# A change to a kernel

A Trainium2 kernel in raw Bass. Each change is traced through the code before it is run; then its result is given, and at the end why.

## The inputs

From the reference program:

~~~python
D_MODEL = 1024
BATCH = 1
SEQ = 512
DEPTH = 2
N_MIXERS = 2
EPS = 1e-6
A_EXPAND = 2
A_WIDTH = A_EXPAND * D_MODEL
A_CHUNK = 128
A_HEADS = 16
A_HEAD_DIM = A_WIDTH // A_HEADS
B_GROUPS = ((128, 1), (512, 4), (2048, 16))
B_N_GROUPS = len(B_GROUPS)
B_HEADS = 16
B_HEAD_DIM = 64
B_WIDTH = B_HEADS * B_HEAD_DIM
B_QKV = B_N_GROUPS * 3 * B_WIDTH
B_TOTAL_HEADS = B_N_GROUPS * B_HEADS
REL_BUCKETS = 32
REL_EXACT = 8
REL_MAX_DISTANCE = 1024
N_A_LAYERS = (DEPTH + 1) // 2
N_B_LAYERS = DEPTH // 2
NEG_INF = -1e30
N_MEM = 256
N_A_LAYERS_2 = DEPTH // 2
N_B_LAYERS_2 = DEPTH - N_A_LAYERS_2
QBLOCK = 128
TOK_HEADS = 12
HEAD_DIM = 64
MEM_HEADS = 4
MEM_HEAD_DIM = 64
TOK_WIDTH = TOK_HEADS * HEAD_DIM
MEM_WIDTH = MEM_HEADS * MEM_HEAD_DIM
MIX_WIDTH = TOK_WIDTH + MEM_WIDTH
MLA_Q_RANK = 256
MLA_KV_RANK = 128
MLA_NOPE = 64
MLA_ROPE = 32
MLA_V = HEAD_DIM
ROPE_THETA = 10000.0
MLA_IN = MLA_Q_RANK + MLA_KV_RANK + MLA_ROPE + MEM_WIDTH
NSA_GROUPS = 2
NSA_BRANCHES = 3
def setup_inputs(seed=0):
    out = dict(first_inputs(seed))
    for name, value in second_inputs(seed + 1).items():
        if name != "x":
            out[name + "_2"] = value
    return out
def setup_inputs(seed=0):
    import zlib
    import numpy as np
    out = dict(_drawn_inputs(seed))
    spreads = {}
    factors = {'mla_q_norm_g_2': 8.0,
     'mla_kv_norm_g_2': 8.0,
     'cmp_pos_2': 5.051,
     'cmp_b1_2': 28.338,
     'mem_2': 2.824,
     'w_mem_kv_2': 2.788}
    for name, (base, spread) in spreads.items():
        noise = np.random.default_rng([zlib.crc32(name.encode()), seed]).standard_normal(out[name].shape)
        drawn = base * np.exp(spread * noise) if base else spread * noise
        out[name] = __import__('jax').numpy.asarray(drawn.astype(out[name].dtype))
    for name, factor in factors.items():
        out[name] = (out[name] * factor).astype(out[name].dtype)
    return out
~~~

## The kernel

This version passes the check below. Parts that the changes do not touch are left out, as marked.

~~~python
import math
from contextlib import ExitStack
import numpy as np
import concourse.bass as bass
from concourse import mybir
F32 = mybir.dt.float32
F32R = mybir.dt.float32r
ALU = mybir.AluOpType
ACT = mybir.ActivationFunctionType
AX = mybir.AxisListType
P = 128
SEQ, D = 512, 1024
TT = SEQ // P
KD = D // P
# ... lines 15 to 22 left out
N_MEM = 256
HEADS = 12
# ... lines 25 to 35 left out
BIG = 3e38
# ... lines 37 to 48 left out
    def step(self, name, *labels, by=1):
        self.total[name] = self.total.get(name, 0) + by
        for label in labels or (None,):
            self.value[name, label] = self.total[name]
        return by
    def at(self, name, label=None):
        return self.known[name, label] if self.known else 1
SIGNALS = """
# ... lines 57 to 63 left out
    hot_loaded ident_loaded kv_copied kv_kept kvf_read masked
    maxed mem_high mem_kv_back mem_kv_copied mem_kv_stored mem_loaded
    mem_split mem_turned mix_const0 mix_ready mix_split
    nq_read nsa_const o0_permuted o1_weighted o_read p_turned
    panel_loaded0 panel_loaded1 pool_step pos_loaded product_done pt_copied
    qmem_read rope_loaded roped rows_done centered mean_square rstd
    scored spatial_done spatial_read squared squared_x stored
    table_ones turned turned_high u_read ukv_read_k ukv_read_v
# ... lines 72 to 78 stand in the diff
    panels, ids = [], {}
    def rows(w, k0, nk, c0, n):
        return w[k0 * P:(k0 + nk) * P, c0:c0 + n].rearrange("(k p) n -> p k n", p=P)
    def add(name, pieces):
# ... lines 83 to 87 left out
    def down(name, w, kt):
        for k0 in range(0, kt, 2):
            add(name, [(0, 2, D, D, rows(w, k0, 2, 0, D))])
# ... lines 91 to 154 left out
def build(nc, A, out, scratch, ctx, counts):
    step, at = counts.step, counts.at
    sem = {name: ctx.enter_context(nc.semaphore(name)) for name in SIGNALS.split()}
    panels, ids, widths = weight_panels(A)
    base = [(nc.sbuf_base + 63) // 64 * 64]
    def at_off(name, shape, off, dt=F32):
        return nc.alloc_sbuf_tensor_at(name, shape, dt, offset=off)
# ... lines 162 to 164 left out
    KB = 1024
    ident = at_off("ident", [P, P], place(512))
    small = at_off("small", [P, 512], place(2 * KB))
    X = at_off("x_rows", [P, TT, D], place(16 * KB))
    xt0 = place(32 * KB)
# ... lines 170 to 178 left out
    RAW = [at_off(f"raw{i}", [P, 2048], raw0 + 8 * KB * i) for i in range(2)]
# ... lines 180 to 190 left out
    ps = [ctx.enter_context(nc.psum_tensor(f"bank{i}", [P, 512], F32)) for i in range(8)]
# ... lines 192 to 199 left out
    BS = at_off("b_s_all", [P, 2048], r0)
# ... lines 201 to 255 left out
    nQM = at_off("nsa_q_mem", [P, 2, SEQ], rg + 28 * KB)
    nK = at_off("nsa_k_t", [P, 2, SEQ], rg + 32 * KB)
    nV = at_off("nsa_v_rows", [P, TT, 2, P], rg + 36 * KB)
    nG = at_off("nsa_gates", [P, TT, HEADS, 3], rg + 40 * KB)
# ... lines 260 to 262 left out
    nCT = at_off("cmp_p_t", [P, TT, 3, P], xt0)
    nHH = at_off("mix1_high", [P, KD, SEQ], rg, F32R)
    nHL = at_off("mix1_low", [P, KD, SEQ], rg + 41 * KB, F32R)
# ... lines 266 to 268 left out
    nKV = at_off("nsa_mem_kv", [P, 4, N_MEM], rg + 71 * KB)
    nCD = at_off("cmp_dist", [P, TT, NC], rg + 75 * KB)
    nCN = at_off("cmp_mask_add", [P, TT, NC], rg + 75 * KB + 512)
# ... lines 272 to 277 stand in the diff
             "l01": (("w_out", 0), (34, 74), ("gate", 0, 1, 0), (42, 50, 58, 66)),
             "l02": (("down", 0, 1), (12, 20), "kv_a", (0, 64, 48, 56)),
             "l10": (("down", 1, 0), (16, 24), "nsa_a", (0, 8, 48, 56)),
             "l11": (("w_out", 1), (16, 57), ("gate", 1, 1, 0), (24, 65, 32, 73)),
             "l12": (("down", 1, 1), (0, 8), None, None)}
# ... lines 283 to 310 left out
    SS = small[:, 0:16]
# ... lines 312 to 316 left out
    DS = small[:, 208:224]
    RD = small[:, 224:240]
# ... lines 319 to 326 left out
        return dict(scores=scores, view=view, scale=scale, bias=bias, heads=heads, turns=turns,
                    values=values, finish=finish, width=width)
# ... lines 329 to 332 left out
    def dilated_tasks(g, hf):
        out = []
        bQT, bKT = bQs[(2 * g + hf) % 2], bKs[(g, hf) == (0, 1)]
        if g == 0:
            for b in range(TT):
                lo, hi = (64 if b == 0 else 0), (192 if b == TT - 1 else 256)
                for j in range(4):
                    sc, hd, tn, va = [], [], [], []
# ... lines 341 to 357 left out
        for r in range(TT):
            for q in range(2):
                sc, hd, tn, va = [], [], [], []
# ... lines 361 to 369 left out
                out.append(task(sc, lambda t: t.rearrange("p (e c) -> p e c", e=4), B_SCALE,
                                keys_reversed(P, q, 4, 0, P), hd, tn, va,
                                ("copy", heads_of(bO[g], r, g0, 4), 256),
# ... lines 373 to 398 stand in the diff
        opened.clear()
        for j in range(HEADS // 2):
            for t in range(TT):
                for h in (2 * j, 2 * j + 1):
                    W = P * (t + 1)
                    row_task(out, qT[0:96, h, P * t:P * t + P], kT[0:96, h, 0:W], MLA_SCALE,
                             mCM[:, MW - P * t:MW - P * t + W], W, lambda w, h=h: mV[:, w, h * 64:h * 64 + 64],
                             j, 64 * (h % 2), t)
        return mem_tasks(out, mQM, mKV)
# ... lines 408 to 414 stand in the diff
                    for g in range(2):
                        W = P * (t + 1)
# ... lines 417 to 423 stand in the diff
        for hf in range(2):
# ... lines 425 to 430 stand in the diff
    def _(sp):
        sp.dma_start(ident[:], A["ident"]).then_inc(sem["ident_loaded"], step("ident_loaded", by=16))
        def load_x(t):
            sp.dma_start(X[:, t, :], A["x"][t * P:(t + 1) * P, :]).then_inc(sem[f"x_loaded{t}"], step(f"x_loaded{t}", by=16))
        load_x(0)
        for g, pieces in enumerate(panels):
# ... lines 437 to 441 left out
            for off, n, pitch, w, src, *parts in pieces:
                if pitch == w:
                    q = parts[0] if parts else slice(0, P)
                    dst = RAW[g % 2][q, off:off + n * w].rearrange("p (n w) -> p n w", n=n)
                else:
                    dst = bass.AP(RAW[g % 2], off, [[2048, P], [pitch, n], [1, w]])
# ... lines 448 to 453 left out
    def _(pe):
# ... lines 455 to 458 left out
        def edge_part(g, i, a, jobs, last):
            cols = slice(256 * a, 256 * a + 256)
            for j, (o, operands) in enumerate(jobs):
                for kk in range(4):
                    lh, ll, rh, rl = operands(kk, 4 * i + kk, *homes[g])
                    pe.matmul(o[:, cols], lh, rh[:, cols], start=a == 0 and i == 0 and kk == 0, stop=False,
                              skip_group_check=True)
                    pe.matmul(o[:, cols], lh, rl[:, cols], start=False, stop=False, skip_group_check=True)
                    ins = pe.matmul(o[:, cols], ll, rh[:, cols], start=False, stop=a == 1 and i == 1 and kk == 3,
                                    skip_group_check=True)
# ... lines 469 to 475 left out
            pe.wait_ge(sem["xt_ready"], at("xt_ready", (s, 1)))
# ... lines 477 to 482 left out
            pe.wait_ge(sem["xt_ready"], at("xt_ready", (s, 3)))
# ... lines 484 to 511 left out
        def down(name, kt, hh, hl, ready, free, s):
            gs = ids[name]
            def accumulate(g, i, kk, t, start, stop):
                k = 2 * i + kk
                for half in range(2):
                    a = kk * D + half * 512
                    ins = mm3(ps[2 * t + half][:], hh[:, k, t * P:t * P + P], hl[:, k, t * P:t * P + P],
                              homes[g][0][:, a:a + 512], homes[g][1][:, a:a + 512], start, stop)
                return ins
            for i, g in enumerate(gs[:-2]):
                pe.wait_ge(sem["w_low_ready"], at("w_low_ready", g))
                for kk in range(2):
                    ready(2 * i + kk)
                    for t in range(TT):
                        if i == 0 and kk == 0:
                            free(t)
                        ins = accumulate(g, i, kk, t, i == 0 and kk == 0, False)
                ins.then_inc(sem["product_done"], step("product_done", ("panel", g)))
            last = len(gs) - 1
            order = [(0, last - 1), (0, last), (1, last - 1), (1, last)]
            for t, i in order + [(2, last - 1), (2, last), (3, last - 1), (3, last)]:
                if t < 2:
                    pe.wait_ge(sem["w_low_ready"], at("w_low_ready", gs[i]))
                for kk in range(2):
                    ready(2 * i + kk)
                    ins = accumulate(gs[i], i, kk, t, False, i == last and kk == 1)
                if i == last:
                    labels = [("acc", name, t)] + ([("panel", gs[-2]), ("panel", gs[-1])] if t == TT - 1 else [])
                    ins.then_inc(sem["product_done"], step("product_done", *labels))
                elif t >= 2:
                    turn_row(s, t - 2)
# ... lines 543 to 552 left out
        def attend_slot(name, s):
# ... lines 554 to 559 left out
                    pe.wait_ge(sem["masked"], at("masked", (name, s - 1)))
# ... lines 561 to 566 left out
                            ins.then_inc(sem["scored"], step("scored", (name, m)))
            if 2 <= s < N + 2:
                m = s - 2
                pe.wait_ge(sem["exp_done"], at("exp_done", (name, m)))
                if m >= 1:
                    pe.wait_ge(sem["pt_copied"], at("pt_copied", (name, m - 1)))
                for i, (a, w) in enumerate(tasks[m]["turns"]):
                    ins = pe.transpose(ps[6][0:w, i * P:(i + 1) * P], SBs[m % 4][:, a:a + w], ident[:])
                ins.then_inc(sem["p_turned"], step("p_turned", (name, m)))
            if s % 2 and 5 <= s < N + 4:
# ... lines 577 to 580 left out
                for m in (s - 5, s - 4):
                    pe.wait_ge(sem["pt_copied"], at("pt_copied", (name, m)))
# ... lines 583 to 587 left out
                    ins.then_inc(sem["weighted"], step("weighted", (name, m)))
        def product_beside(name, jobs, free, beside):
            slot = 0
            gs = ids[name]
            for i, g in enumerate(gs):
                pe.wait_ge(sem["w_low_ready"], at("w_low_ready", g))
                for j, (o, operands) in enumerate(jobs):
# ... lines 595 to 597 left out
                        ins = mm3(o, *operands(kk, i * 4 + kk, *homes[g]), i == 0 and kk == 0, i == 1 and kk == 3)
                    labels = ([("acc", name, j)] if i else []) + ([("panel", g)] if j == len(jobs) - 1 else [])
                    if labels:
# ... lines 601 to 607 stand in the diff
                if u < N // 2:
                    a, b = 2 * u, 2 * u + 1
                    if u >= 2:
                        pe.wait_ge(sem["masked"], at("masked", (name, b - 4)))
                    for n in (a, b):
                        (lo, hi, q, k), = tasks[n]["scores"]
                        pe.matmul(ps[n % 4][:, lo:hi], q, k, start=True,
                                  stop=True).then_inc(sem["scored"], step("scored", (name, n)))
                if 2 <= u < N // 2 + 2:
                    for m in (2 * u - 4, 2 * u - 3):
                        pe.wait_ge(sem["p_scaled"], at("p_scaled", (name, m)))
                        if m >= 2:
                            pe.wait_ge(sem["pt_copied"], at("pt_copied", (name, m - 2)))
                        for i, (c, w) in enumerate(tasks[m]["turns"]):
                            ins = pe.transpose(ps[4 + m % 2][0:w, i * P:(i + 1) * P], SBs[m % 6][:, c:c + w], ident[:])
                        ins.then_inc(sem["p_turned"], step("p_turned", (name, m)))
                if u >= 3:
                    a, b = 2 * u - 6, 2 * u - 5
# ... lines 626 to 649 stand in the diff
                pe.wait_ge(sem["o_read"], at("o_read", (("b", 2, 1), 7)))
            if c:
                pe.wait_ge(sem["mix_split"], at("mix_split", (0, t)))
            for k in range(4):
                ins = pe.transpose(ps[4 + t][:, k * P:(k + 1) * P],
                                   bO[0][:, t, 512 * c + k * P:512 * c + (k + 1) * P], ident[:])
# ... lines 656 to 731 left out
                pe.wait_ge(sem["xt_ready"], at("xt_ready", ("s0", j)))
# ... lines 733 to 827 left out
        first, second = ids["mla_in"]
# ... lines 829 to 836 left out
                pe.wait_ge(sem["xt_ready"], at("xt_ready", ("l00", t)))
# ... lines 838 to 842 left out
            pe.wait_ge(sem["xt_ready"], at("xt_ready", ("l00", t)))
# ... lines 844 to 889 left out
        attend_pairs("mla")
        def mix_free(name):
            tasks = ATT[name][0]
            def free(t):
# ... lines 894 to 900 stand in the diff
        ffn(0, 1, "l01", "l02")
        def token_tiles(name, i, w, bank, col, tiles):
            g = ids[name][i]
            for t in tiles:
                for kk in range(4):
                    ins = mm3(ps[bank][:, tile(t)], *token(w, col, 128, tile(t), XTH, XTL)(kk, 4 * i + kk, *homes[g]),
                              i == 0 and t == 0 and kk == 0, i == 1 and kk == 3)
            return ins
        first, second = ids["kv_a"]
        jobs = [(ps[j][:], feature(512, j * P, XTH, XTL)) for j in range(3)]
        pe.wait_ge(sem["xt_ready"], at("xt_ready", ("l02", 1)))
# ... lines 912 to 916 left out
        pe.wait_ge(sem["xt_ready"], at("xt_ready", ("l02", 3)))
        for i, g in enumerate((first, second)):
            edge_part(g, i, 1, jobs, None)
            ins = token_tiles("kv_a", i, 512, 3, 384, (2, 3))
            labels = [("panel", g)] + ([("acc", "kv_a", 0)] if i else [])
            ins.then_inc(sem["product_done"], step("product_done", *labels))
        for i, g in enumerate(ids["kv_b"]):
# ... lines 924 to 927 left out
            labels = [("panel", g)] + ([("acc", "kv_b", 0)] if i else [])
# ... lines 929 to 968 left out
        def compressed_beside(u):
            if u == 1:
                pe.wait_ge(sem["gates_t_read"], at("gates_t_read"))
# ... lines 972 to 990 stand in the diff
    def _(act):
        done = [0]
        def prepare(g):
            while done[0] <= min(g, len(panels) - 1):
# ... lines 995 to 999 left out
                act.activation(homes[n][0][:, 0:w], RAW[n % 2][:, 0:w], ACT.Copy).then_inc(sem["w_high_ready"], step("w_high_ready", n))
                done[0] += 1
        def after(name, j, labels_only=False):
# ... lines 1003 to 1005 left out
        def split_turned(s, t, hh, perm=False):
            act.wait_ge(sem["turned"], at("turned", (s, t)))
            for b in range(2):
                dst = hh[:, 4 * b:4 * b + 4, t:SEQ:4] if perm else hh[:, 4 * b:4 * b + 4, t * P:(t + 1) * P]
                ins = act.activation(dst, ps[2 * t + b][:].rearrange("p (k n) -> p k n", k=4), ACT.Copy)
            ins.then_inc(sem["turned_high"], step("turned_high", (s, t)))
        def square_rows(t, src, to, **more):
            return act.activation(SPARE[1][:, :, t * P:(t + 1) * P], src.rearrange("p (k n) -> p k n", k=KD), ACT.Square,
                                  accum_out=SS[:, to:to + 1], **more)
# ... lines 1015 to 1023 left out
        def rows(s, y):
            kind = ROWS[s][0]
            def measure(t):
# ... lines 1027 to 1029 left out
                else:
                    act.wait_ge(sem["product_done"], at("product_done", ("acc", y, t)))
                    for half in range(2):
                        ins = act.activation(SPARE[1][:, 4 * half:4 * half + 4, t * P:(t + 1) * P],
                                             ps[2 * t + half][:].rearrange("p (k n) -> p k n", k=4), ACT.Square,
                                             scale=D ** -0.5,
                                             accum_out=SS[:, 4 * t + half:4 * t + half + 1])
# ... lines 1037 to 1057 left out
        def attend_slot(name, s):
            tasks, SBs, PTs = ATT[name]
            N = len(tasks)
            if 2 <= s < N + 2:
                m = s - 2
                act.wait_ge(sem["p_turned"], at("p_turned", (name, m)))
                if m >= 4:
                    act.wait_ge(sem["weighted"], at("weighted", (name, m - 4)))
                w = P * len(tasks[m]["turns"])
                act.activation(PTs[m % 4][:, 0:w], ps[6][:, 0:w], ACT.Copy).then_inc(sem["pt_copied"], step("pt_copied", (name, m)))
            if s < N:
                act.wait_ge(sem["maxed"], at("maxed", (name, s)))
# ... lines 1070 to 1076 stand in the diff
            for n in range(N + 8):
                if n < N:
                    act.wait_ge(sem["masked"], at("masked", (name, n)))
                    for a, b, m, d in tasks[n]["heads"]:
                        ins = act.activation(SBs[n % 6][:, a:b], SBs[n % 6][:, a:b], ACT.Exp, bias=m, scale=-1.0,
                                             accum_out=d)
                    ins.then_inc(sem["exp_done"], step("exp_done", (name, n)))
                if 4 <= n < N + 4:
                    m = n - 4
                    act.wait_ge(sem["p_turned"], at("p_turned", (name, m)))
                    if m >= 4:
                        act.wait_ge(sem["weighted"], at("weighted", (name, m - 4)))
                    w = P * len(tasks[m]["turns"])
                    act.activation(PTs[m % 4][:, 0:w], ps[4 + m % 2][:, 0:w], ACT.Copy).then_inc(sem["pt_copied"], step("pt_copied", (name, m)))
                if n >= 8 and tasks[n - 8]["closes"]:
# ... lines 1092 to 1099 stand in the diff
                after(("v", c), t)
                act.activation(V[:, t, 512 * c:512 * c + 512], ps[4 * (c % 2) + t][:], ACT.Gelu_apprx_tanh).then_inc(sem["v_read"], step("v_read", (c, t)))
            if c < 3:
                prepare(ids["v", c][-1] + 2)
        for b in range(4):
            act.wait_ge(sem["mem_turned"], at("mem_turned", b))
            act.activation(MTH[:, 2 * b:2 * b + 2, :], ps[b][:].rearrange("p (k n) -> p k n", k=2), ACT.Copy).then_inc(sem["mem_high"], step("mem_high", b))
        prepare(ids["v", 3][-1] + 2)
        for l in range(2):
            for j in range(4):
                after(("mem", l), j)
                act.activation(KVS[:, l, j, :], ps[4 * l + j][:, 0:256], ACT.Copy).then_inc(sem["mem_kv_copied"], step("mem_kv_copied", (l, j)))
# ... lines 1112 to 1116 left out
                    act.wait_ge(sem["y_split"], at("y_split", 4 * (c - 2) + 3))
# ... lines 1118 to 1125 left out
                    act.wait_ge(sem["y_multiplied"], at("y_multiplied", 4 * (c - 1) + j))
# ... lines 1127 to 1129 left out
                act.wait_ge(sem["y_multiplied"], at("y_multiplied", h))
                act.activation(YH[:, h, :], U[:, c % 2, j, :], ACT.Copy).then_inc(sem["y_high_ready"], step("y_high_ready", h))
# ... lines 1132 to 1141 left out
        act.wait_ge(sem["xt_ready"], at("xt_ready", ("s1", TT - 1)))
        act.wait_ge(sem["rows_done"], at("rows_done", ("s1", TT - 1)))
        for src, dst, a in ((XTH, XWH, SEQ - 64), (XTH, XWH, 0), (XTL, XWL, SEQ - 64), (XTL, XWL, 0)):
# ... lines 1145 to 1172 left out
        last = ("b", 2, 1)
# ... lines 1174 to 1181 left out
                act.wait_ge(sem["scored"], at("scored", (last, len(ATT[last][0]) - 1)))
# ... lines 1183 to 1266 left out
        ins = act.activation(VV[:, :, 0, :], ps[3][:].rearrange("p (t n) -> p t n", t=TT), ACT.Copy)
# ... lines 1268 to 1289 left out
        for j in range(4):
            after("nsa_a", j)
            act.activation(nQT[:, j, :], ps[j][:], ACT.Copy).then_inc(sem["nq_read"], step("nq_read", ("a", j)))
        prepare(ids["nsa_a"][-1] + 2)
        for j in range(4):
            after("nsa_b", j)
            dst = nQT[:, 4 + j, :] if j < 2 else nQM[:, j - 2, :]
            act.activation(dst, ps[4 + j][:], ACT.Copy).then_inc(sem["nq_read"], step("nq_read", ("b", j)))
        prepare(ids["nsa_b"][-1] + 2)
        prepare(ids["nsa_gates"][-1] + 1)
        for half in range(2):
            act.wait_ge(sem["cmp_shifted"], at("cmp_shifted", half))
            act.activation(nCP[:, 2 * half:2 * half + 2], nCP[:, 2 * half:2 * half + 2],
                           ACT.Exp).then_inc(sem["cmp_exp"], step("cmp_exp", half))
        act.wait_ge(sem["product_done"], at("product_done", ("acc", "nsa_gates", 0)))
        act.activation(nGT[0:36, :], ps[4][0:36, :], ACT.Exp, scale=-1.0).then_inc(sem["gates_t_read"], step("gates_t_read"))
# ... lines 1306 to 1317 stand in the diff
    @block.vector
    def _(dve):
        done = [0]
        chain = [0]
        def prepare(g):
            while done[0] <= min(g, len(panels) - 1):
# ... lines 1324 to 1326 left out
                dve.tensor_tensor(homes[n][1][:, 0:w], RAW[n % 2][:, 0:w], homes[n][0][:, 0:w].bitcast(F32),
                                         ALU.subtract).then_inc(sem["w_low_ready"], step("w_low_ready", n))
                done[0] += 1
        def link(ins):
            chain[0] += 1
            ins.then_inc(sem["dve_step"], 1)
            dve.wait_ge(sem["dve_step"], chain[0])
# ... lines 1334 to 1337 left out
        def low_turned(s, t, hh, hl, signal, perm=False):
            dve.wait_ge(sem["turned_high"], at("turned_high", (s, t)))
            for b in range(2):
                cols = slice(t, SEQ, 4) if perm else slice(t * P, (t + 1) * P)
# ... lines 1342 to 1422 left out
        def attend_slot(name, s):
            tasks, SBs, PTs = ATT[name]
            N = len(tasks)
            if s % 2 == 0 and s < N:
                if s == 0:
                    dve.wait_ge(sem["bias_loaded"], at("bias_loaded", name[1:]))
                for n in (s, s + 1):
                    tk = tasks[n]
                    m_ap, nh, b = tk["width"]
                    if n >= 4:
                        dve.wait_ge(sem["p_turned"], at("p_turned", (name, n - 4)))
# ... lines 1434 to 1436 left out
                    dve.wait_ge(sem["scored"], at("scored", (name, n)))
                    sv = tk["view"]
                    dve.scalar_tensor_tensor(out=sv(SBs[n % 4][:]), in0=sv(ps[4 + n % 2][:]), scalar=tk["scale"],
                                             in1=tk["bias"], op0=ALU.mult, op1=ALU.add).then_inc(sem["masked"], step("masked", (name, n)))
                    dve.wait_ge(sem["masked"], at("masked", (name, n)))
                    dve.tensor_reduce(m_ap, sv(SBs[n % 4][:]), AX.X, ALU.max, negate=True).then_inc(sem["maxed"], step("maxed", (name, n)))
            if s % 2 and 5 <= s < N + 4:
                dve.wait_ge(sem["weighted"], at("weighted", (name, s - 4)))
                for m in (s - 5, s - 4):
                    kind, dst, arg = tasks[m]["finish"]
                    if m == 0 and name == ("b", 1, 0):
# ... lines 1448 to 1466 stand in the diff
                    if tk["bias"] is not None:
                        ins = dve.tensor_tensor_reduce(sb, sc, tk["bias"], -tk["scale"], BIG, ALU.add, ALU.min, m_ap)
                    else:
                        ins = dve.tensor_scalar(sb, sc, -tk["scale"], BIG, ALU.mult, ALU.min, accum_out=m_ap)
                    ins.then_inc(sem["masked"], step("masked", (name, n)))
                if n % 2 and 3 <= n < N + 3:
                    dve.wait_ge(sem["exp_done"], at("exp_done", (name, n - 2)))
                    c = (n - 3) % 8
                    link(dve.reciprocal(RD[:, c:c + 2], DS[:, c:c + 2]))
                    for m in (n - 3, n - 2):
# ... lines 1477 to 1492 stand in the diff
        for c in range(4):
            prepare(ids["v", c][-1] + 1)
            for t in range(TT):
                dve.wait_ge(sem["v_read"], at("v_read", (c, t)))
                link(dve.bn_stats(BN[:, 24 * t + 6 * c:24 * t + 6 * c + 6], V[:, t, 512 * c:512 * c + 512]))
# ... lines 1498 to 1546 left out
                dve.tensor_tensor(u, u, GT[:, j, :], ALU.mult).then_inc(sem["y_multiplied"], step("y_multiplied", h))
            for j in range(4):
                h = 4 * c + j
                dve.wait_ge(sem["y_high_ready"], at("y_high_ready", h))
                dve.tensor_tensor(YL[:, h, :], U[:, c % 2, j, :], YH[:, h, :].bitcast(F32), ALU.subtract).then_inc(sem["y_split"], step("y_split", h))
# ... lines 1552 to 1568 left out
        last = ("b", 2, 1)
# ... lines 1570 to 1740 left out
        for half in range(2):
# ... lines 1742 to 1751 left out
        def compressed_beside(n):
# ... lines 1753 to 1767 left out
            link(dve.tensor_reduce(half_of(CSUM, half), p, AX.X, ALU.add))
            link(dve.tensor_scalar(half_of(CSUM, half), half_of(CSUM, half), 1e-30, None, ALU.max))
            link(dve.reciprocal(half_of(CWGT, half), half_of(CSUM, half)))
            w = half_of(CWGT, half).rearrange("p (t h) -> p t h", t=2)
# ... lines 1772 to 1778 stand in the diff
    @block.gpsimd
    def _(pool):
        chain = [0]
        def load(dst, src, name, label=None):
            pool.dma_start(dst, src).then_inc(sem[name], step(name, label, by=16))
# ... lines 1784 to 1788 left out
        def link(ins):
            chain[0] += 1
            ins.then_inc(sem["pool_step"], 1)
            pool.wait_ge(sem["pool_step"], chain[0])
# ... lines 1793 to 1831 left out
                    pool.wait_ge(sem["masked"], at("masked", (prev, len(ATT[prev][0]) - 1)))
# ... lines 1833 to 1838 left out
                    pool.wait_ge(sem["exp_done"], at("exp_done", (("b", 0, 1), 15)))
# ... lines 1840 to 1906 left out
                pool.wait_ge(sem["cmp_p_turned"], at("cmp_p_turned", TT - 1))
            if i >= 2:
                pool.wait_ge(sem["masked"], at("masked", ("nsa", 16 * i - 1)))
# ... lines 1910 to 1913 left out
            ins.then_inc(sem["slopes_ready"], step("slopes_ready", i))
# ... lines 1915 to 1924 left out
    for g, (w, at) in enumerate(zip(BIAS_W, BIAS_AT)):
# ... lines 1926 to 1941 left out
    half = MLA_ROPE // 2
# ... lines 1943 to 1948 left out
def kernel(**inputs):
# ... lines 1950 to 1956 left out
    for _ in range(2):
# ... lines 1958 to 1960 left out
        scratch = {f"bias{g}": nc.dram_tensor(f"bias{g}", (16, w), F32, kind="Internal").ap()
                   for g, w in enumerate(BIAS_W)}
        scratch["mem_kv"] = nc.dram_tensor("mem_kv", (2, P, 1024), F32, kind="Internal").ap()
        scratch["kv"] = nc.dram_tensor("kv", (2, P, 1024), F32, kind="Internal").ap()
# ... lines 1965 to 1970 left out
~~~

## The check

Each version is built for the chip and then run in the instruction-level simulator with its race detector on. The run must end, and the outputs must be finite and agree with the reference within bounds. A version can fail by a data race, a semaphore race, a deadlock, NaN or inf, wrong values, a read of memory that it has not written, or a refusal by the build. The simulator fills memory that was never written with NaN and refuses most reads of bytes that still belong to an earlier tile. The race detector takes semaphore waits and drains, with what follows from them, as order. Queue order serves between TensorE's matmuls and transposes, except in the row-tile case below; on another engine it does not order a compute instruction's write after an earlier compute instruction's read, whatever the distance. It also counts as data races, when nothing orders them, two engines on one PSUM bank and 32-partition quadrant, reads included; two matmuls from different row tiles of one tiling mode into one bank and quadrant; and two Pool instructions in which different Q7 cores both read or both write the same 16 partitions, the cores being counted from each operand's start partition. A wait on an engine's compute instruction covers its earlier compute instructions. Most reads of SBUF or PSUM bytes last written under another tensor's name are refused, padding included.

## Change 1, to the kernel above

~~~diff
--- before.py
+++ after.py
@@ -72,7 +72,7 @@
     up_read uq_read uq_tail_read v_normed v_read variance
     w1_loaded w_high_ready w_low_ready weighted wrap_ready ws_copied
     ws_loaded ws_turned x_added x_loaded0 x_loaded1 x_loaded2
-    x_loaded3 xt_ready y_high_ready y_multiplied y_split p_scaled
+    x_loaded3 xt_ready y_high_ready y_multiplied y_split p_scaled rows_read pair_turned
     slopes_ready pair_done pair_high pair_split  cmp_v_spread gates_turned gates_t_read
 """
 def weight_panels(A):
@@ -272,6 +272,7 @@
     nCP = at_off("cmp_p", [P, TT, HEADS, NC], rg + 77 * KB)
     VBD = at_off("cmp_v_spread", [P, 2, P], rg + 84 * KB)
     KBD = at_off("cmp_k_spread", [P, 2, NC], rg + 85 * KB)
+    nOR = [at_off(f"nsa_o_rows{i}", [P, TT, P], xt0 + (6 + 2 * i) * KB) for i in range(2)]
     nGT = at_off("nsa_gates_t", [P, SEQ], xt0 + 30 * KB)
     EDGES = {"s1": ("a_out", (0, 8), ("b", 0, 0, "q"), (64, 72, 80, 32)),
              "l00": (("down", 0, 0), (0, 8), "mla_in", (16, 44, 52, 60)),
@@ -373,26 +374,26 @@
                                 (bM[:, g, r, g0:g0 + 7:2], 4, r)))
         return out
     opened = []
-    def row_task(out, q, k, scale, bias, W, v, pair, o, t, gate=None, first=True, last=True):
+    def row_task(out, q, k, scale, bias, W, v, pair, o, t, gate=None, first=True, last=True, keep=8):
         n = len(out)
-        s = n % 8
+        s = n % keep
         tk = task([(0, W, q, k)], lambda t, W=W: t[:, 0:W], scale, bias,
                   [(0, W, NM[:, s:s + 1], DS[:, s:s + 1])],
                   [(P * w, P) for w in range(W // P)],
                   [v(w) for w in range(W // P)], gate, (NM[:, s:s + 1], 1, 0))
         tk.update(bank=6 + pair % 2, rows=slice(o, o + 64), cols=slice(P * t, P * t + P), first=first, last=last,
-                  pair=pair, opens=o == 0 and t == 0 and first, closes=o == 64 and t == TT - 1 and last)
+                  pair=pair, tile=t, opens=o == 0 and t == 0 and first, closes=o == 64 and t == TT - 1 and last)
         if tk["opens"]:
             opened.append(pair)
         tk["behind"] = opened[-3] if tk["opens"] and len(opened) > 2 else None
         out.append(tk)
-    def mem_tasks(out, q_mem, kv):
+    def mem_tasks(out, q_mem, kv, keep=8):
         for j in range(2):
             for t in range(TT):
                 for s in (0, 64):
                     c = 128 * j + s
                     row_task(out, q_mem[s:s + 64, j, P * t:P * t + P], kv[s:s + 64, j, :], HD_SCALE, None, N_MEM,
-                             lambda w, c=c: kv[:, 2 + w, c:c + 64], HEADS // 2 + j, s, t)
+                             lambda w, c=c: kv[:, 2 + w, c:c + 64], HEADS // 2 + j, s, t, keep=keep)
         return out
     def mla_tasks():
         out = []
@@ -408,7 +409,7 @@
     def nsa_tasks():
         out = []
         opened.clear()
-        mem_tasks(out, nQM, nKV)
+        mem_tasks(out, nQM, nKV, 16)
         for i in range(HEADS // 2):
             for t in range(TT):
                 for br in range(2):
@@ -417,7 +418,7 @@
                         row_task(out, nQT[64 * g:64 * g + 64, i, P * t:P * t + P], nK[64 * g:64 * g + 64, br, 0:W],
                                  HD_SCALE, nAB[2 * (i % 2) + g][:, MW - P * t:MW - P * t + W], W,
                                  lambda w, g=g, br=br: nV[:, w, br, g * 64:g * 64 + 64], i, 64 * g, t,
-                                 nG[:, t, 2 * i + g, br + 1:br + 2], br == 0, br == 1)
+                                 nG[:, t, 2 * i + g, br + 1:br + 2], br == 0, br == 1, 16)
         return out
     ATT = {}
     for g in range(3):
@@ -425,6 +426,14 @@
             ATT[("b", g, hf)] = (dilated_tasks(g, hf), bSB, bPT)
     ATT["mla"] = (mla_tasks(), mSB, mPT)
     ATT["nsa"] = (nsa_tasks(), nSB, nPT)
+    ROW_STEPS = len(ATT["nsa"][0]) // 2
+    PAIR_OF, ROW_TURNS, CMP_TURNS = {}, {}, {0: 0, 1: 1, 2: 2, 4: 3}
+    for q, j in enumerate((6, 7, 0, 1, 2, 3, 4, 5)):
+        begin, per_half = (4 * q, 2) if j >= 6 else (8 * (q - 1), 4)
+        for v in range(begin, begin + 2 * per_half):
+            PAIR_OF[v] = (j, nOR[q % 2])
+        for half in range(2):
+            ROW_TURNS[min(begin + (half + 1) * per_half + 1, ROW_STEPS)] = (j, half, nOR[q % 2])
     MIX = {"mla": (mHH, mHL), "nsa": (nHH, nHL)}
     block = ctx.enter_context(nc.Block())
     @block.sync
@@ -601,7 +610,7 @@
                         ins.then_inc(sem["product_done"], step("product_done", *labels))
                     beside(slot)
                     slot += 1
-        def attend_pairs(name, beside=None):
+        def attend_pairs(name):
             tasks, SBs, PTs = ATT[name]
             N = len(tasks)
             for u in range(N // 2 + 3):
@@ -626,24 +635,66 @@
                     pe.wait_ge(sem["pt_copied"], at("pt_copied", (name, b)))
                     if tasks[a]["behind"] is not None:
                         pe.wait_ge(sem["pair_split"], at("pair_split", (name, tasks[a]["behind"])))
-                    compressed = name == "nsa" and tasks[a]["pair"] < HEADS // 2
-                    if compressed and tasks[a]["opens"]:
-                        i = tasks[a]["pair"]
-                        for t in range(TT):
-                            pe.matmul(ps[tasks[a]["bank"]][:, t * P:t * P + P], VBD[:, i % 2, :], nCT[:, t, i // 2, :],
-                                      start=t == 0, stop=False, skip_group_check=True)
                     parts = len(tasks[a]["values"])
                     for i in range(parts):
                         for m in (a, b):
                             tk = tasks[m]
                             ins = pe.matmul(ps[tk["bank"]][tk["rows"], tk["cols"]], tk["values"][i],
                                             PTs[m % 4][:, i * P:(i + 1) * P],
-                                            start=tk["first"] and i == 0 and not compressed,
-                                            stop=tk["last"] and i == parts - 1, skip_group_check=compressed)
+                                            start=tk["first"] and i == 0, stop=tk["last"] and i == parts - 1)
                             if i == parts - 1:
                                 ins.then_inc(sem["weighted"], step("weighted", (name, m)))
-                if beside:
-                    beside(u)
+        def attend_rows(beside):
+            name = "nsa"
+            tasks, SBs, PTs = ATT[name]
+            N = len(tasks)
+            for u in range(N // 2 + 4):
+                if u < N // 2:
+                    a, b = 2 * u, 2 * u + 1
+                    if u >= 2:
+                        pe.wait_ge(sem["masked"], at("masked", (name, b - 4)))
+                    for n in (a, b):
+                        (lo, hi, q, k), = tasks[n]["scores"]
+                        pe.matmul(ps[n % 4][:, lo:hi], q, k, start=True,
+                                  stop=True).then_inc(sem["scored"], step("scored", (name, n)))
+                if 2 <= u < N // 2 + 2:
+                    for m in (2 * u - 4, 2 * u - 3):
+                        pe.wait_ge(sem["exp_done"], at("exp_done", (name, m)))
+                        if m >= 2:
+                            pe.wait_ge(sem["pt_copied"], at("pt_copied", (name, m - 2)))
+                        for i, (c, w) in enumerate(tasks[m]["turns"]):
+                            ins = pe.transpose(ps[4 + m % 2][0:w, i * P:(i + 1) * P], SBs[m % 6][:, c:c + w], ident[:])
+                        ins.then_inc(sem["p_turned"], step("p_turned", (name, m)))
+                v = u - 3
+                bank = ps[6 + v % 2]
+                if v >= 2:
+                    pe.wait_ge(sem["rows_read"], at("rows_read", v - 2))
+                    if v - 2 in ROW_TURNS:
+                        j, half, _ = ROW_TURNS[v - 2]
+                        pe.wait_ge(sem["pair_split"], at("pair_split", (name, j, half)))
+                    if v - 2 in CMP_TURNS:
+                        pe.wait_ge(sem["cmp_pt_copied"], at("cmp_pt_copied", CMP_TURNS[v - 2]))
+                if 0 <= v < ROW_STEPS:
+                    a, b = 2 * v, 2 * v + 1
+                    pe.wait_ge(sem["pt_copied"], at("pt_copied", (name, b)))
+                    for m in (a, b):
+                        parts = len(tasks[m]["values"])
+                        for i, rows in enumerate(tasks[m]["values"]):
+                            ins = pe.matmul(bank[:, 64 * (m % 2):64 * (m % 2) + 64], PTs[m % 4][:, i * P:(i + 1) * P], rows,
+                                            start=i == 0, stop=i == parts - 1)
+                    ins.then_inc(sem["weighted"], step("weighted", (name, v)))
+                if v in ROW_TURNS:
+                    j, half, rows = ROW_TURNS[v]
+                    pe.wait_ge(sem["rows_read"], at("rows_read", ("half", j, half)))
+                    for e in range(2):
+                        o, t = bank[:, 256 + e * P:256 + e * P + P], 2 * half + e
+                        if j < HEADS // 2:
+                            pe.matmul(o, VBD[:, j % 2, :], nCT[:, t, j // 2, :], start=True, stop=False)
+                            ins = pe.matmul(o, rows[:, t, :], ident[:], start=False, stop=True)
+                        else:
+                            ins = pe.transpose(o, rows[:, t, :], ident[:])
+                    ins.then_inc(sem["pair_turned"], step("pair_turned", (j, half)))
+                beside(u)
         def turn_half(c, t):
             pe.wait_ge(sem["mix_ready"], at("mix_ready", (c, t)))
             if c == 0:
@@ -894,7 +945,7 @@
                 if t == 2:
                     pe.wait_ge(sem["pt_copied"], at("pt_copied", (name, len(tasks) - 1)))
                 if t == 3:
-                    pe.wait_ge(sem["pair_split"], at("pair_split", (name, tasks[-1]["pair"])))
+                    pe.wait_ge(sem["pair_split"], at("pair_split", (name, 7) if name == "mla" else (name, 5, 1)))
             return free
         down(("w_out", 0), 8, mHH, mHL, lambda k: pe.wait_ge(sem["pair_split"], at("pair_split", ("mla", k))),
              mix_free("mla"), "l01")
@@ -972,19 +1023,15 @@
                 for t in range(TT):
                     ins = pe.transpose(ps[7][:, 36 * t:36 * t + 36], nGT[0:36, tile(t)], ident[0:36, 0:36])
                 ins.then_inc(sem["gates_turned"], step("gates_turned"))
-            if 3 <= u < 7:
-                t = u - 3
+            if u - 3 in CMP_TURNS:
+                t = CMP_TURNS[u - 3]
                 pe.wait_ge(sem["cmp_p_ready"], at("cmp_p_ready", t // 2))
-                if t:
-                    pe.wait_ge(sem["cmp_pt_copied"], at("cmp_pt_copied", t - 1))
                 for c in range(3):
-                    ins = pe.transpose(ps[7][:, c * P:(c + 1) * P],
+                    ins = pe.transpose(ps[6 + (u - 3) % 2][:, P + c * P:P + (c + 1) * P],
                                        nCP[:, t, 4 * c:4 * c + 4, :].rearrange("p h n -> p (h n)"), ident[:])
                 ins.then_inc(sem["cmp_p_turned"], step("cmp_p_turned", t))
-            if u == 6:
-                pe.wait_ge(sem["cmp_pt_copied"], at("cmp_pt_copied", TT - 1))
-        attend_pairs("nsa", compressed_beside)
-        down(("w_out", 1), 8, nHH, nHL, lambda k: pe.wait_ge(sem["pair_split"], at("pair_split", ("nsa", k))),
+        attend_rows(compressed_beside)
+        down(("w_out", 1), 8, nHH, nHL, lambda k: pe.wait_ge(sem["pair_split"], at("pair_split", ("nsa", k, 1))),
              mix_free("nsa"), "l11")
         ffn(1, 1, "l11", "l12")
     @block.scalar
@@ -1070,7 +1117,7 @@
                 for a, b, m, d in tasks[s]["heads"]:
                     ins = act.activation(SBs[s % 4][:, a:b], SBs[s % 4][:, a:b], ACT.Exp, bias=m, accum_out=d)
                 ins.then_inc(sem["exp_done"], step("exp_done", (name, s)))
-        def attend_pairs(name, beside=None):
+        def attend_pairs(name):
             tasks, SBs, PTs = ATT[name]
             N = len(tasks)
             HH = MIX[name][0]
@@ -1092,8 +1139,30 @@
                     j = tasks[n - 8]["pair"]
                     act.wait_ge(sem["weighted"], at("weighted", (name, n - 8)))
                     act.activation(HH[:, j, :], ps[tasks[n - 8]["bank"]][:], ACT.Copy).then_inc(sem["pair_high"], step("pair_high", (name, j)))
-                if beside:
-                    beside(n)
+        def attend_rows(beside):
+            name = "nsa"
+            tasks, SBs, PTs = ATT[name]
+            N = len(tasks)
+            for n in range(N + 8):
+                if n < N:
+                    act.wait_ge(sem["masked"], at("masked", (name, n)))
+                    (a, b, m, d), = tasks[n]["heads"]
+                    act.activation(SBs[n % 6][:, a:b], SBs[n % 6][:, a:b], ACT.Exp, bias=m, scale=-1.0,
+                                   accum_out=d).then_inc(sem["exp_done"], step("exp_done", (name, n)))
+                if 4 <= n < N + 4:
+                    m = n - 4
+                    act.wait_ge(sem["p_turned"], at("p_turned", (name, m)))
+                    if m >= 4:
+                        act.wait_ge(sem["weighted"], at("weighted", (name, m // 2 - 2)))
+                    w = P * len(tasks[m]["turns"])
+                    act.activation(PTs[m % 4][:, 0:w], ps[4 + m % 2][:, 0:w], ACT.Copy).then_inc(sem["pt_copied"], step("pt_copied", (name, m)))
+                v = (n - 7) // 2
+                if n % 2 and v in ROW_TURNS:
+                    j, half, _ = ROW_TURNS[v]
+                    act.wait_ge(sem["pair_turned"], at("pair_turned", (j, half)))
+                    act.activation(nHH[:, j, 256 * half:256 * half + 256], ps[6 + v % 2][:, 256:512],
+                                   ACT.Copy).then_inc(sem["pair_high"], step("pair_high", (name, j, half)))
+                beside(n)
         first_rows()
         for c in range(4):
             for t in range(TT):
@@ -1306,12 +1375,12 @@
         def compressed_beside(n):
             if n == 20:
                 prepare(ids["nsa_gates"][-1] + 2)
-            if n % 2 and 7 <= n < 15:
-                t = (n - 7) // 2
+            if n % 2 and (n - 7) // 2 in CMP_TURNS:
+                t = CMP_TURNS[(n - 7) // 2]
                 act.wait_ge(sem["cmp_p_turned"], at("cmp_p_turned", t))
-                act.activation(nCT[:, t], ps[7][:, 0:384].rearrange("p (c n) -> p c n", c=3),
+                act.activation(nCT[:, t], ps[6 + (n - 7) // 2 % 2][:, P:512].rearrange("p (c n) -> p c n", c=3),
                                ACT.Copy).then_inc(sem["cmp_pt_copied"], step("cmp_pt_copied", t))
-        attend_pairs("nsa", compressed_beside)
+        attend_rows(compressed_beside)
         rows("l11", ("w_out", 1))
         ffn(1, 1)
         rows("l12", ("down", 1, 1))
@@ -1448,19 +1517,15 @@
                         dve.wait_ge(sem["o0_permuted"], at("o0_permuted"))
                     o = 256 * (m % 2)
                     dve.tensor_copy(dst, ps[7][:, o:o + arg].rearrange("p (h d) -> p h d", d=64)).then_inc(sem["o_read"], step("o_read", (name, m)))
-        def attend_pairs(name, beside=None):
+        def attend_pairs(name):
             tasks, SBs, PTs = ATT[name]
             N = len(tasks)
             HH, HL = MIX[name]
             for n in range(N + 9):
-                if beside:
-                    beside(n)
                 if n < N:
                     tk = tasks[n]
                     m_ap = tk["width"][0]
                     sb, sc = tk["view"](SBs[n % 6]), tk["view"](ps[n % 4])
-                    if name == "nsa" and n >= 16 and n % 16 == 0:
-                        dve.wait_ge(sem["slopes_ready"], at("slopes_ready", n // 16 - 1))
                     if n >= 6:
                         dve.wait_ge(sem["p_turned"], at("p_turned", (name, n - 6)))
                     dve.wait_ge(sem["scored"], at("scored", (name, n)))
@@ -1477,16 +1542,63 @@
                         tk = tasks[m]
                         rd = RD[:, m % 8:m % 8 + 1]
                         sb = tk["view"](SBs[m % 6])
-                        if tk["finish"] is not None:
-                            ins = dve.tensor_scalar(sb, sb, rd, tk["finish"], ALU.mult, ALU.mult)
-                        else:
-                            ins = dve.tensor_scalar(sb, sb, rd, None, ALU.mult)
+                        ins = dve.tensor_scalar(sb, sb, rd, None, ALU.mult)
                         ins.then_inc(sem["p_scaled"], step("p_scaled", (name, m)))
                 if n >= 9 and tasks[n - 9]["closes"]:
                     j = tasks[n - 9]["pair"]
                     dve.wait_ge(sem["pair_high"], at("pair_high", (name, j)))
                     dve.tensor_tensor(HL[:, j, :], ps[tasks[n - 9]["bank"]][:], HH[:, j, :].bitcast(F32),
                                       ALU.subtract).then_inc(sem["pair_split"], step("pair_split", (name, j)))
+        def attend_rows(beside):
+            name = "nsa"
+            tasks, SBs, PTs = ATT[name]
+            N = len(tasks)
+            def finish(v):
+                dve.wait_ge(sem["weighted"], at("weighted", (name, v)))
+                tk = tasks[2 * v]
+                (j, rows), t, bank = PAIR_OF[v], tk["tile"], ps[6 + v % 2]
+                c = 2 * v % 16
+                if j < HEADS // 2:
+                    br = 0 if tk["first"] else 1
+                    link(dve.reciprocal(RD[:, c:c + 2], DS[:, c:c + 2]))
+                    link(dve.tensor_tensor(RD[:, c:c + 2], RD[:, c:c + 2], nG[:, t, 2 * j:2 * j + 2, br + 1], ALU.mult))
+                else:
+                    link(dve.reciprocal(RD[:, c:c + 2], DS[:, c:c + 2]))
+                for g in range(2):
+                    o, w, dst = bank[:, 64 * g:64 * g + 64], RD[:, c + g:c + g + 1], rows[:, t, 64 * g:64 * g + 64]
+                    if j >= HEADS // 2 or br == 0:
+                        ins = dve.tensor_scalar(dst, o, w, None, ALU.mult)
+                    else:
+                        ins = dve.scalar_tensor_tensor(out=dst, in0=o, scalar=w, in1=dst, op0=ALU.mult, op1=ALU.add)
+                labels = [v] + [("half", j, t // 2)] * (t % 2 and tk["last"])
+                ins.then_inc(sem["rows_read"], step("rows_read", *labels))
+                if not tk["last"]:
+                    dve.wait_ge(sem["rows_read"], at("rows_read", v))
+            for n in range(N + 10):
+                beside(n)
+                if n < N:
+                    tk = tasks[n]
+                    m_ap = tk["width"][0]
+                    sb, sc = tk["view"](SBs[n % 6]), tk["view"](ps[n % 4])
+                    if n >= 16 and n % 16 == 0:
+                        dve.wait_ge(sem["slopes_ready"], at("slopes_ready", n // 16 - 1))
+                    if n >= 6:
+                        dve.wait_ge(sem["p_turned"], at("p_turned", (name, n - 6)))
+                    dve.wait_ge(sem["scored"], at("scored", (name, n)))
+                    if tk["bias"] is not None:
+                        ins = dve.tensor_tensor_reduce(sb, sc, tk["bias"], -tk["scale"], BIG, ALU.add, ALU.min, m_ap)
+                    else:
+                        ins = dve.tensor_scalar(sb, sc, -tk["scale"], BIG, ALU.mult, ALU.min, accum_out=m_ap)
+                    ins.then_inc(sem["masked"], step("masked", (name, n)))
+                v = (n - 9) // 2
+                if n % 2 and 0 <= v < ROW_STEPS:
+                    finish(v)
+                if n % 2 and v in ROW_TURNS:
+                    j, half, _ = ROW_TURNS[v]
+                    cols = slice(256 * half, 256 * half + 256)
+                    dve.wait_ge(sem["pair_high"], at("pair_high", (name, j, half)))
+                    dve.tensor_tensor(nHL[:, j, cols], ps[6 + v % 2][:, 256:512], nHH[:, j, cols].bitcast(F32),
+                                      ALU.subtract).then_inc(sem["pair_split"], step("pair_split", (name, j, half)))
         dve.memset(HALF, -0.5).then_inc(sem["half_ready"], step("half_ready"))
         dve.memset(RB[32:33, :], 1.0).then_inc(sem["table_ones"], step("table_ones"))
         first_rows()
@@ -1772,7 +1884,7 @@
             link(dve.tensor_tensor(w, w, nG[:, 2 * half:2 * half + 2, :, 0], ALU.mult))
             dve.tensor_tensor(p, p, over_keys(CWGT, half), ALU.mult).then_inc(sem["cmp_p_ready"], step("cmp_p_ready", half))
         dve.wait_ge(sem["product_done"], at("product_done", ("acc", "nsa_gates", 0)))
-        attend_pairs("nsa", compressed_beside)
+        attend_rows(compressed_beside)
         rows("l11", ("w_out", 1))
         ffn(1, 1)
         rows("l12", ("down", 1, 1))
~~~

### Trace

**Step 1. Hunks in order.**
- SIGNALS gains `rows_read` and `pair_turned`.
- `nOR` adds two 2 KiB row buffers at xt0+6 KB and xt0+8 KB.
- `row_task` and `mem_tasks` gain `keep`. NSA uses 16 columns of NM and DS, and `tile` is recorded.
- `ROW_STEPS`, `PAIR_OF`, `ROW_TURNS` and `CMP_TURNS` are new tables.
- PE: `attend_pairs` loses its compressed branch and its `beside`. `attend_rows` puts row products in banks 6 and 7 columns 0:128, and half turns in columns 256:512.
- `mix_free` and the waits before w_out 1 take half labels.
- PE `compressed_beside` moves the compressed transposes to bank 6+v%2, columns 128:512.
- ACT: `attend_rows` copies exp, PT and half turns. Its `compressed_beside` reads the moved columns.
- DVE: `attend_rows` has `finish(v)`, which reads bank 6+v%2 columns 0:128 and writes `nOR`. A subtract on columns 256:512 follows.

**Step 2. Tables.** `mem_tasks` gives 2·4·2 = 16 tasks, and the six pairs give 6·4·2·2 = 96, so N = 112 and ROW_STEPS = 56.
PAIR_OF gives pair 6 v 0–3, pair 7 v 4–7, pair 0 v 8–15, and pair 5 v 48–55.
ROW_TURNS keys are 3, 5, 7, 9, 13, 17, 21, ..., 49, 53 and min(57, 56) = 56.
Loop ends: PE u reaches 59, so v = 56. ACT n = 119 gives (119-7)/2 = 56. DVE n = 121 gives 56. Every turn has all three partners.

**Step 3. Space and names.** `nCT` is 4·3·128·4 = 6144 bytes from xt0, so `nOR[0]` starts exactly after it, and the pair ends at xt0+10 KB, below `nGT` at +30 KB. Other residents of that range are in omitted lines.
The first write of `rows` for a tile is `tensor_scalar` (mem, or br 0). The br 1 read of `in1=dst` comes after `dve.wait_ge(sem["rows_read"], at("rows_read", v))`, because br 0 has `last` false. The read is initialised and ordered.
DS is `small[:, 208:224]` and RD is `small[:, 224:240]`, 16 columns each. The width of NM is left out.

**Step 4. Could PE hang?** At v = 5 (u = 8), PE has issued scores up to task 17, then waits `rows_read` 3 and `pair_split` (6,0). DVE gives them at n = 15. ACT gives `pair_high` at n = 13. The scores they need are already issued.
At v = 56, PE waits for half (5,1), labelled at v = 55. DVE reaches `finish(55)` at n = 119, needing only weighted 55. No cycle appears.

**Step 5. PSUM arithmetic.** Each row product is a group of its own with `start=i == 0`. The second group's start clears bits, not data, and the first is already complete. In the turn, VBD starts and `rows @ ident` accumulates before the next e starts. Per the Trainium skill on PSUM, nothing is lost. [128 keys × 128 queries]ᵀ times V rows gives query rows, and DVE weights them by nG/DS. The values look right.

**Step 6. PE against DVE inside one bank.** At v = 0 (u = 3), PE increments weighted 0, then `beside(3)` transposes into `ps[6][:, 128:512]`. DVE reads `ps[6][:, 0:64]` in `finish(0)` at n = 9. Is the transpose finished by then?
DVE at n = 9 has passed `dve.wait_ge(sem["scored"], ...)` for task 9, and PE issues task 9 at u = 4, after `beside(3)`. The wait covers earlier PE instructions. The same holds for every v with 2v+9 < 112.
At v = 53 that cover is gone: n = 115 is not below N, so no scored wait is executed.

**Step 7. The tail, v = 53.** PE at u = 56 does the products into bank 7 and `ins.then_inc(sem["weighted"], ...)`. Then, as 53 is in ROW_TURNS as (5, 0), it waits `rows_read` of half (5,0), labelled by v = 51 and already waited. It then writes `bank[:, 256 + e * P:...]` of bank 7.
DVE at n = 115 enters `finish(53)`, waits weighted 53, and reads bank 7 columns 0:64 and 64:128. Its `pair_high` wait comes only after `finish`. Neither side waits for the other, so a PE write and a DVE read share bank 7 in all quadrants. PE's `rows_read` 53 wait comes only at v = 55. Columns differ, but the bank is the unit.

**Step 8. ACT against DVE, first trip.** ACT at n = 7 waits `cmp_p_turned` 0 and reads `ps[6][:, P:512]`. DVE at n = 9 reads `ps[6][:, 0:64]`. What orders them?
- DVE's waits are p_turned 3, scored 9 and weighted 0. Scored 9 follows PE u = 4 scores, which waited masked 5. Weighted 0 follows pt_copied 1, from ACT n = 5.
- p_turned 3 needs exp_done 3. No wait reaches ACT's n = 7 copy.
- PE's wait on `cmp_pt_copied` 0 is at v = 2 (u = 5), later than scored 9.
- In reverse, ACT n = 7 waits masked 7 and p_turned 3, while `finish(0)` comes after masked 9.

The printed waits leave these two reads unordered. Part of DVE's `compressed_beside` is left out, so one wait there could cover this trip.

**Step 9. The same shape in a middle trip.** v = 13 is a half turn of pair 0. ACT at n = 33 waits `pair_turned`, then reads bank 7 columns 256:512. DVE at n = 35 waits scored 35 and weighted 13, then reads bank 7 columns 0:128 in `finish(13)`, and only afterwards waits `pair_high`.
PE reached scored 35 at u = 17 after waiting masked 31, not after ACT's copy. Weighted 13 rests on pt_copied 27, ACT n = 31. The ACT copy at n = 33 is later. No order exists either way, and the first such place is v = 3, with ACT n = 13 and DVE n = 15.
The Trainium skill's PSUM page says that ScalarE and VectorE reads on one bank and quadrant collide even on disjoint columns, and the check counts reads included.

**Step 10. Remaining places.** `nOR[0]` is rewritten by pair 0 from v = 8 after DVE has waited `pair_high` (6,1) at v = 5, which follows PE's turn, so it is safe. PTs m%4 reuse waits weighted m//2-2, the step holding m-4, and closes. Bank 7 with the gate transposes is first overwritten at u = 4, after `cmp_p_ready` 0 in `beside(3)`, whose DVE producer multiplied by nG beforehand.

**Step 11. Weighing.** No hang, illegal operand or wrong value was found. The bank sharing is ordered for writes by the scored waits up to v = 51. It is not ordered between ACT's turn copies and DVE's `finish` of the same v, nor between PE and DVE at v = 53. The earliest is the compressed copy or v = 3, both a PSUM bank conflict. The forecast is a data race report.

Verdict before the run: it fails with a data race (chance of passing: 7 in 100).

### Result

The version failed with a data race.

~~~text
PsumBankConflict: PSUM bank conflict (core 0): DVE READ(bank6) and the earlier Activation READ(bank6) both use PSUM bank 6, partitions 0-31, and nothing orders them: the earlier instruction is Activation instruction #1093 and engine DVE is only synchronized with Activation instructions through #1088.
Prior Instruction I-19082 : ACT Activation wait:S[cmp_p_turned]>=1 out=[dt.float32@cmp_p_t_169_set:[[1536, 128], [1, 384]]] in=[dt.float32@bank6_set+128:[[512, 128], [1, 384]], 0, 1, 0] func=ActivationFunctionType.Copy  update:S[cmp_pt_copied]++1
Current Instruction I-22278 : DVE TensorScalarPtr wait:S[dve_step]>=166 out=[dt.float32@nsa_o_rows0_184_set:[[512, 128], [1, 64]]] in=[dt.float32@bank6_set:[[512, 128], [1, 64]], dt.float32@small_50_set+224:[[512, 128], [1, 1]]] op0=AluOpType.mult reverse0=False op1=AluOpType.bypass reverse1=False apply_transpose=False is_tensor_scalar_addr=False is_scalar_tensor_tensor=False is_tensor_tensor_scan=False negate_second_output=False 
~~~

## Trying a fix

Steps 8 and 9 found this. The message's bank 6 readers are ACT's `cmp_pt_copied` copy at n = 7, columns 128:512, and DVE's `finish(0)` into `nsa_o_rows0`, synchronized only through Activation #1088 of #1093. `finish` needs the same trip's ACT copy first, which also closes step 7.

~~~diff
--- before.py
+++ after.py
@@ -1592,4 +1592,9 @@
                     ins.then_inc(sem["masked"], step("masked", (name, n)))
                 v = (n - 9) // 2
+                if n % 2 and v in CMP_TURNS:
+                    dve.wait_ge(sem["cmp_pt_copied"], at("cmp_pt_copied", CMP_TURNS[v]))
+                if n % 2 and v in ROW_TURNS:
+                    j, half, _ = ROW_TURNS[v]
+                    dve.wait_ge(sem["pair_high"], at("pair_high", (name, j, half)))
                 if n % 2 and 0 <= v < ROW_STEPS:
                     finish(v)
@@ -1597,5 +1602,4 @@
                     j, half, _ = ROW_TURNS[v]
                     cols = slice(256 * half, 256 * half + 256)
-                    dve.wait_ge(sem["pair_high"], at("pair_high", (name, j, half)))
                     dve.tensor_tensor(nHL[:, j, cols], ps[6 + v % 2][:, 256:512], nHH[:, j, cols].bitcast(F32),
                                       ALU.subtract).then_inc(sem["pair_split"], step("pair_split", (name, j, half)))
~~~

Each ACT copy from bank 6 or 7, and the PE writes it waited for, now precede `finish(v)` on that bank. The new risk is a cycle, but a turn at v needs only rows finished by v-1 at the latest, and `scored` 2v+9 already follows PE's `cmp_p_ready` wait. Bank reuse still waits for `rows_read` and `pair_split` or `cmp_pt_copied`. What remains is a second fault in left-out lines, such as the width of NM or the residents beside `nOR`. Chance of passing: 80 in 100.

The patched version passed the check.

The run confirms that no race is left in the simulator; the patched version was not run on a chip. The patch cures the fault: DVE reads the row product only after ACT's read of the same bank and the PE writes behind it. The compressed copies, the half turns and v = 53 were mended together, so no hunk is proven alone. It gives up the overlap of `finish(v)` with that trip's ACT copy and, at v = 53, with PE's half turn; up to v = 51 the `scored` wait already put the PE writes before `finish(v)`. The row products of the change stay.

## Why change 1 failed

The deciding rule stands in the check and on the Trainium skill's PSUM page: two engines on one bank and quadrant conflict, reads included, even at disjoint columns. Before the change, DVE read no row product beside these copies. It read a closing bank only after `pair_high`. The page measured wrong data for overlapping ScalarE and VectorE reads, so a chip run could be harmed when the two overlap. The failing version was not run on a chip.

The trace in hindsight. Step 8 decided it, with the very pair of reads in the message. Its one doubt, a possible wait in the omitted part of DVE's `compressed_beside`, is settled by the message: nothing orders the two reads.

Steps 7 and 9 name further places of the same kind: PE's half turn against `finish(53)`, and ACT's half-turn copies from v = 3 on. The first run stopped before them, so it shows neither. The patched version orders both through the earlier `pair_high` wait. Step 3 left the width of NM and the other residents beside `nOR` to omitted lines, and the check of the patched version reported no fault there.

To carry over. When a change lets two engines use one PSUM bank and 32-partition quadrant, in separate columns or not, trace for every trip, the tail included, a chain of waits that puts one engine's access before the other's, reads against reads too. A wait on the shared producer does not order its two readers.
